# A change to a kernel

A Trainium2 kernel in raw Bass. Each change is traced through the code before it is run; then its result is given, and at the end why.

## The inputs

From the reference program:

~~~python
D_MODEL = 2048
BATCH = 1
SEQ = 512
DEPTH = 2
W_CONV = D_MODEL // 2
HEAD_DIM = 64
N_Q_HEADS = (D_MODEL // 2) // HEAD_DIM
N_KV_HEADS = N_Q_HEADS // 4
GQA_GROUP = N_Q_HEADS // N_KV_HEADS
W_ATT = N_Q_HEADS * HEAD_DIM
W_KV = N_KV_HEADS * HEAD_DIM
W_MIX = W_CONV + W_ATT
IN_SPLITS = [W_CONV, W_CONV, W_CONV, W_ATT, W_KV, W_KV, W_ATT]
W_IN = sum(IN_SPLITS)
CONV_WIDTH = 31
CONV_PAD = CONV_WIDTH // 2
WINDOW = 128
BLK = 128
NUM_BUCKETS = 32
MAX_DISTANCE = 128
PLE_DIM = 256
EPS = 1e-6
NEG = -1e30
DEPTH_2 = 1
N_MIXERS = 3
NORM_EPS = 1e-6
NEG_INF = -1e30
TINY = 1e-30
Q_BLOCK = 128
N_BUCKETS = 32
BUCKET_MAX_DIST = 2048
N_BIAS_HEADS = 16
LRU_WIDTH = D_MODEL
LRU_BLOCKS = 8
LRU_BLOCK_W = LRU_WIDTH // LRU_BLOCKS
CONV_W = 4
LRU_C = 8.0
DIL_PATTERNS = ((128, 1), (512, 4), (2048, 16))
N_DIL = len(DIL_PATTERNS)
DIL_HEADS = 16
DIL_HEAD_DIM = 64
DIL_WIDTH = DIL_HEADS * DIL_HEAD_DIM
DIL_IN_COLS = N_DIL * 3 * DIL_WIDTH + DIL_WIDTH
NSA_HEADS = 16
WIN = 512
def setup_inputs(seed=0):
    out = dict(first_inputs(seed))
    for name, value in second_inputs(seed + 1).items():
        if name != "x":
            out[name + "_2"] = value
    return out
def setup_inputs(seed=0):
    import zlib
    import numpy as np
    out = dict(_drawn_inputs(seed))
    spreads = {}
    factors = {'norm_g': 5.199,
     'conv_b': 3.633,
     'cln_g': 6.242,
     'cln_b': 6.936,
     'sink': 8.0,
     'pe_g': 15.867,
     'a_b_r_2': 40.429,
     'a_b_i_2': 8.0,
     'a_conv_b_2': 2.743}
    for name, (base, spread) in spreads.items():
        noise = np.random.default_rng([zlib.crc32(name.encode()), seed]).standard_normal(out[name].shape)
        drawn = base * np.exp(spread * noise) if base else spread * noise
        out[name] = jnp.asarray(drawn.astype(out[name].dtype))
    for name, factor in factors.items():
        out[name] = (out[name] * factor).astype(out[name].dtype)
    return out
~~~

## The kernel

This version passes the check below. Parts that the changes do not touch are left out, as marked.

~~~python
import concourse.bass as bass
from concourse import mybir
from contextlib import ExitStack, contextmanager
D = 2048
S = 512
P = 128
NT = D // P
DEPTH = 2
WC = D // 2
CT = WC // P
DH = 64
HQ, HKV, GQ = 16, 4, 4
TAPS = 31
MID = TAPS // 2
BLK = 128
NB = S // BLK
PK = 2
TAPS2 = 4
EPS = 1e-6
NEG = -1e30
LRU_C = 8.0
UT = 8
UW = UT * P
RING = 4
WARM = 4
LOW_PARTS = 4
A_U, KV_U, Z_U, OUT_U, PE_U, PG_U = 48, 8, 32, 32, 4, 32
# ... lines 28 to 33 left out
LAYER_U = PG0 + PG_U
GROUPS = 8
GROUP_U = 5
# ... lines 37 to 41 left out
WG0 = WP0 + 4
UNITS = WG0 + 32
N_KV, N_Z, N_OUT, N_PG, LAYER_N = 24, 28, 44, 60, 76
NB0 = DEPTH * LAYER_N
PAIRS = HQ // 2 * NB
BLOCKS = (1, 2, 0, 3)
Z_STEPS = 3 * CT + 1
Z_CUTS = [0, 8] + [8 + 31 * t + k for t in range(CT) for k in (10, 20, 31)]
UNITS_AT = [[u for u in range(Z_U) if Z_CUTS[s] <= u * UT + UT - 1 < Z_CUTS[s + 1]] for s in range(Z_STEPS)]
assert Z_CUTS[-1] == Z_U * UT
V_PEG, V_CB, V_LG, V_LB, V_SINK, V_CW = 0, 16, 24, 32, 40, 56
LV_W = V_CW + CT * TAPS
W_FG, W_PRE, W_POST, W_CB, W_BR, W_BI, W_LAM, W_CW = (16 * i for i in range(8))
W_NORM = W_CW + NT * TAPS2
V2_W = W_NORM + (DEPTH + 1) * NT
A_STEPS = TAPS + 4
LAYER_STEPS = CT * A_STEPS + 200
class Steps:
    def __init__(self, eng, sem):
        self.eng, self.sem, self.base, self.n = eng, sem, 0, 0
    def did(self, ins):
        ins.then_inc(self.sem, 1)
        self.n += 1
    def settle(self, back=0):
        self.eng.wait_ge(self.sem, self.base + (self.n - back))
    @contextmanager
    def loop(self, lo, hi, per):
        base, n = self.base, self.n
        with self.eng.Fori(lo, hi) as i:
            self.base, self.n = base + (i * per + (n - lo * per) if per else n), 0
            yield i
            assert self.n == per, (self.n, per)
        self.base, self.n = base, n + per * (hi - lo)
def keys_of(b):
    lo = max(0, b - 1)
    return lo, min(NB, b + 2) - lo
HB = BLK // 2
def near_keys(b, half):
    q = b * BLK + half * HB
    return max(0, q - BLK), min(S, q + HB + BLK)
VALUE_STEPS = (((1, 0, 320), (3, 320, 512), (3, 256, 320), (2, 128, 448), (0, 0, 192)),
# ... lines 83 to 89 left out
HB = BLK // 2
TURN_ORDER = [(b, hh, m) for hh in range(2) for b in (0, 3) for m in range(2)] +              [(b, hh, m) for hh in range(2) for b in (1, 2) for m in range(3)]
def queries_of(kb):
    lo, n = keys_of(kb)
    return (0, 2, 5, 8)[kb], lo, n
def build(nc, x, pin, lvec, vec2, relb, onehot, band, eye, w, out):
    F, R32 = mybir.dt.float32, mybir.dt.float32r
    ACT, ALU = mybir.ActivationFunctionType, mybir.AluOpType
    ctx = ExitStack()
    with ctx:
        def sb(name, cols, dt=F):
            return ctx.enter_context(nc.sbuf_tensor(name, [P, cols], dt))
        def sem(name):
            return ctx.enter_context(nc.semaphore(name))
        def tl(buf, t):
            return buf[:, bass.ds(t * S, S)]
        H = sb("H", NT * S)
        AR = 0
        PT = 2
        VT, KT, QT = 4, 6, 8
        XC = 8
        XH = sb("XH", NT * S, R32)
        XL = sb("XL", NT * S, R32)
        raw = sb("raw", RING * UW)
        WH = sb("WH", RING * UW, R32)
        WL = sb("WL", RING * UW, R32)
        Y = sb("Y", NT * S)
        a2 = sb("a2", 6 * S)
        T = sb("T", 6 * S)
        acc = sb("acc", S)
        rs = sb("rs", S)
# ... lines 121 to 130 left out
        XCH, XCL = (XCH0, XCH1), (XCL0, XCL1)
        PH, PL = (nc.alloc_sbuf_tensor_at(n, [P, PK * S], R32, offset=nc.lookup_mloc(a2).addr + (1 + i) * PK * S * 4)
                  for i, n in enumerate(("PH", "PL")))
        SPLIT = nc.alloc_sbuf_tensor_at("SPLIT", [P, 2 * S], R32, offset=nc.lookup_mloc(T).addr + 4 * S * 4)
        banks = [ctx.enter_context(nc.psum_tensor(n, [P, S], F))
                 for n in ("acc0", "acc1", "att", "stat", "sc0", "sc1", "tr0", "tr1")]
        G, VB, N, SC, TR = banks[0:2], banks[2], banks[3], banks[4:6], banks[6:8]
        FOUR = banks[4:8]
        OUT_BANKS = (FOUR[0], FOUR[1], G[0], G[1])
        TRIO = (G[0], G[1], SC[0])
        QUAD = (G[0], G[1], SC[0], SC[1])
        E_BANKS = (SC[0], SC[1], G[0], G[1])
        def e_tile(t):
            return tl(T, 2 + t) if t < 4 else tl(a2, t - 4) if t < 6 else tl(Y, t - 6)
        NEAR = slice(BLK - 1, 3 * BLK)
        X_LEAD = 11
        def sum_part(k, low):
            if k >= 4 * DEPTH:
                return tl(PL if low else PH, k - 4 * DEPTH)
            return tl(SPLIT, low)
        def whole_sum(k):
            return (TR[1] if k == 4 * DEPTH + 1 else VB)[:, :]
        X_PARTS = ((0, 1), (1, 2), (2, 4), (4, 6), (6, 8), (8, 10), (10, 12), (12, 16))
        TXT = (H, nc.alloc_sbuf_tensor_at("TX1", [P, 10 * BLK], F, offset=nc.lookup_mloc(Y).addr + 15 * S * 4))
        TXW = (NT * S, 10 * BLK)
        TX = [TXT[0][:, 0:10 * BLK], TXT[1][:, :]]
        assert nc.lookup_mloc(a2).addr == nc.lookup_mloc(Y).addr + NT * S * 4
        def pbuf(b, hh):
            if b in (1, 2):
                c = (10 + 3 * hh if b == 1 else 6 + 3 * hh) * BLK
                return (H if b == 1 else a2)[:, c:c + 3 * BLK]
            if b == 3 and hh:
                return acc[:, 0:2 * BLK]
            c = (18 + 2 * hh if b == 0 else 22) * BLK
            return a2[:, c:c + 2 * BLK]
        def turned(kb, hh):
            o, _, n = queries_of(kb)
            return TX[hh][:, o * BLK:(o + n) * BLK]
        def turned_of(b, hh):
            lo, n = keys_of(b)
            o = queries_of(lo)[0] + b - queries_of(lo)[1]
            return TX[hh].rearrange("p (j q) -> p j q", q=BLK)[:, o:o + 2 * n - 1:2, :]
        def turn_place(b, hh):
            if b in (0, 3):
                return (TR[0], TR[1]), 4 * hh + 2 * (b == 3)
            return ((SC[0], SC[1]), (VB, N))[hh], 3 * (b == 2)
        def turned_of_both(b, far, hh, r):
            place = lambda b: queries_of(keys_of(b)[0])[0] + b - queries_of(keys_of(b)[0])[1]
            o, far_o, n = place(b), place(far), keys_of(b)[1]
            return bass.AP(TXT[hh], o * BLK + r * HB, [[TXW[hh], P], [(far_o - o) * BLK, 2], [2 * BLK, n], [1, HB]])
        def sbank(b, hh):
            if b in (1, 2):
                return (SC, (VB, N))[b - 1][hh][:, 0:3 * BLK]
            c = 0 if b == 0 else 2 * BLK
            return TR[hh][:, c:c + 2 * BLK]
        h_spill = nc.dram_tensor("h_spill", [P, NT * S], F).ap()
        line_dram = nc.dram_tensor("bias_line", [HQ, S], F)
        bias_dram = nc.dram_tensor("bias_band", [HQ, P, 3 * BLK], F).ap()
        raw_in = [sem(f"raw_in{s}") for s in range(RING)]
        wh_ready = sem("wh_ready")
        wl_ready = sem("wl_ready")
        w_used = sem("w_used")
# ... lines 193 to 207 left out
        tile_out = sem("tile_out")
# ... lines 209 to 232 left out
        ln_th = sem("ln_th")
        vtr_done = sem("vtr_done")
        v_ready = sem("v_ready")
        z_th = sem("z_th")
        scores_done = sem("scores_done")
        scores_taken = sem("scores_taken")
        exp_done = sem("exp_done")
        probs_ready = sem("probs_ready")
        tr_done = sem("tr_done")
        pt_ready = sem("pt_ready")
        pv_done = sem("pv_done")
        att_ready = sem("att_ready")
        att_far = sem("att_far")
        ph_ready = sem("ph_ready")
        pl_ready = sem("pl_ready")
        e_done = sem("e_done")
        e_out = sem("e_out")
        esq_ready = sem("esq_ready")
        esum_ready = sem("esum_ready")
        g_th = sem("g_th")
        fvar_ready = sem("fvar_ready")
        xc_ready = sem("xc_ready")
        xch_ready = sem("xch_ready")
        xcl_ready = sem("xcl_ready")
        gt_th = sem("gt_th")
        ri_taken = sem("ri_taken")
        la_ready = sem("la_ready")
        lru_exp = sem("lru_exp")
        var_ready = sem("var_ready")
        lru_root = sem("lru_root")
        y2_ready = sem("y2_ready")
        osq_ready = sem("osq_ready")
        osum_ready = sem("osum_ready")
        h_copied = sem("h_copied")
        h2_ready = sem("h2_ready")
        wg_th = sem("wg_th")
        o_ready = sem("o_ready")
        dve_chain = sem("dve_chain")
        block = ctx.enter_context(nc.Block())
        @block.sync
        def _(sp):
            def load(v, s):
                sp.dma_start(raw[:, s * UW:(s + 1) * UW],
                             w[bass.ds(v, 1)].rearrange("a p n -> (a p) n")).then_inc(raw_in[s], 16)
            def units(first, lo, hi, order=(0, 1, 2, 3)):
                with sp.Fori(0, (hi - lo) // RING) as i:
                    for s in range(RING):
                        sp.wait_ge(wl_ready, first + (i * RING + (lo + s + 1)))
                        load(first + (i * RING + (lo + order[s] + RING)), s)
            def pair_units(first, lo, hi):
                units(first, lo, hi, (0, 2, 1, 3))
            def gate_order(g):
                return (0, 1, 2, 3, 4) if g == 0 else (1, 0, 2, 3, 4)
            def h_dma(c, store, first=False):
                part = slice(c * 4 * S, (c + 1) * 4 * S)
                if store:
                    sp.dma_start(h_spill[:, part], H[:, part]).then_inc(h_out[c], 16)
                else:
                    sp.dma_start(H[:, part], x[:, part] if first else h_spill[:, part]).then_inc(h_in[c], 16)
            def load_bias(t):
                c = 3 * S
                sp.dma_start(a2[:, c:c + 6 * BLK].rearrange("p (g k) -> p g k", g=2),
                             bias_dram[2 * t:2 * t + 2].rearrange("g q k -> q g k")).then_inc(bias_in, 16)
            def load_x(c):
                part = slice(X_PARTS[c][0] * S, X_PARTS[c][1] * S)
                sp.dma_start(H[:, part], x[:, part]).then_inc(x_in[c], 16)
            def load_half(v, s, h, done):
                sp.dma_start(raw[:, s * UW + h * UW // 2:s * UW + (h + 1) * UW // 2],
                             w[v][:, h * UW // 2:(h + 1) * UW // 2]).then_inc(done, 16)
            load_half(0, 0, 0, lead_in[0])
            load_x(0)
            load_half(2, 1, 0, lead_in[1])
            load_x(1)
# ... lines 306 to 320 left out
            for s in range(RING):
                sp.wait_ge(wl_ready, s + 1)
                load(RING + s, s)
            for ly in range(DEPTH):
# ... lines 325 to 367 left out
            for n in range(GROUPS * GROUP_U):
                sp.wait_ge(wl_ready, RG0 - RING + n + 1)
                load(RG0 + n // GROUP_U * GROUP_U + gate_order(n // GROUP_U)[n % GROUP_U], n % RING)
            pair_units(B0, WO0 - RING - B0, WO0 - B0)
# ... lines 372 to 389 left out
        def _(pool):
            def lows(lo, hi):
                with pool.Fori(lo // RING, hi // RING) as i:
                    for s in range(RING):
                        pool.wait_ge(wh_ready, i * RING + (s + 1))
                        for k in range(LOW_PARTS):
                            c = slice(s * UW + k * UW // LOW_PARTS, s * UW + (k + 1) * UW // LOW_PARTS)
                            part = pool.tensor_tensor(WL[:, c], raw[:, c], WH[:, c].bitcast(F), ALU.subtract)
                        part.then_inc(wl_ready, 1)
            def low_part(s, k):
                c = slice(s * UW + k * UW // LOW_PARTS, s * UW + (k + 1) * UW // LOW_PARTS)
                return pool.tensor_tensor(WL[:, c], raw[:, c], WH[:, c].bitcast(F), ALU.subtract)
            for pair in range(2):
                for k in range(LOW_PARTS):
                    for b in range(2):
                        s = 2 * pair + b
                        if pair == 0 and k < LOW_PARTS // 2:
                            pool.wait_ge(lead_high, b + 1)
                        else:
                            pool.wait_ge(wh_ready, s + 1)
                        part = low_part(s, k)
                        if k < LOW_PARTS - 1:
                            part.then_inc(lead_low, 1)
                        else:
                            part.then_inc(wl_ready, 1)
            lows(RING, UNITS)
        @block.scalar
        def _(act):
            def high(s):
                c = slice(s * UW, (s + 1) * UW)
                act.activation(WH[:, c], raw[:, c], ACT.Copy).then_inc(wh_ready, 1)
            def prep(first, v):
                act.wait_ge(raw_in[v % RING], first * (16 // RING) + 16 * (v // RING + 2))
                act.wait_ge(w_used, first + (v + 1))
                high(v % RING)
            def prep_loop(first, lo, n, i, per):
                act.wait_ge(raw_in[n % RING], first * (16 // RING) + (i * (16 * per // RING) + 16 * ((lo + n) // RING + 2)))
                act.wait_ge(w_used, first + (i * per + (lo + n + 1)))
                high(n % RING)
            def preps(first, lo, hi):
                with act.Fori(0, (hi - lo) // RING) as i:
                    for s in range(RING):
                        prep_loop(first, lo, s, i, RING)
            def xhigh(t, src, scale=1.0):
                act.activation(tl(XH, t), src, ACT.Copy, scale=scale).then_inc(xh_ready, 1)
            def root(dst, count, mean):
                act.wait_ge(stat_done, count)
                act.activation(dst, N[:, :], ACT.Sqrt, bias=eps[:, 0:1], scale=mean).then_inc(root_ready, 1)
            def split_high(k):
                act.activation(sum_part(k, 0), whole_sum(k), ACT.Copy).then_inc(sum_high, 1)
            def norm_col(n, t):
                return v2[:, bass.ds(n * NT + (W_NORM + t), 1)]
# ... lines 442 to 444 left out
            def half_high(s, h):
                c = slice(s * UW + h * UW // 2, s * UW + (h + 1) * UW // 2)
                act.wait_ge(raw_in[s] if h else lead_in[s], 16)
                act.activation(WH[:, c], raw[:, c], ACT.Copy).then_inc(wh_ready if h else lead_high, 1)
            half_high(0, 0)
            act.wait_ge(vec2_in, 16)
            def first_square(t):
                if t >= 3:
                    act.wait_ge(hsum_ready, t - 2)
                act.activation(tl(T, 3 + t % 3), tl(H, t), ACT.Square).then_inc(hsq_ready, 1)
            def first_high(s):
                act.wait_ge(raw_in[s], 16)
                high(s)
# ... lines 458 to 478 left out
            for ly in range(DEPTH):
                u0 = ly * LAYER_U
                n0 = ly * LAYER_N
                def glu_tanh(i, h):
                    act.wait_ge(tile_out, n0 + (i * 6 + (3 * h + 1 + 2)))
                    act.activation(tl(T, h), tl(T, h), ACT.Tanh).then_inc(glu_th, 1)
                def channel(i, h):
                    for k in range(6):
                        prep_loop(u0, A0, 6 * h + k, i, 12)
                        if k == 2:
                            glu_tanh(i, h)
# ... lines 490 to 519 left out
                def values_out(j):
                    act.wait_ge(vtr_done, ly * 2 + (j + 1))
                    act.activation(H[:, VT * S:(VT + 2) * S].rearrange("p (t c) -> p t c", t=NB)[:, :, j * P:(j + 1) * P],
                                   TR[j][:, :].rearrange("p (t c) -> p t c", t=NB), ACT.Copy).then_inc(v_ready, 1)
                def exps(t):
                    st = sm[:, 24 * (t % 2):24 * (t % 2) + 24]
                    for c, b in enumerate(BLOCKS):
                        for hh in range(2):
                            k = 4 * hh + c
                            act.wait_ge(scores_taken, ly * (2 * PAIRS) + (2 * NB * t + 2 * c + hh + 1))
                            act.activation(pbuf(b, hh), pbuf(b, hh), ACT.Exp, scale=-1.0, bias=st[:, k:k + 1],
                                           accum_out=st[:, 8 + k:9 + k])
                    for hh in range(2):
                        sink = act.activation(st[:, 16 + 4 * hh:20 + 4 * hh], st[:, 4 * hh:4 * hh + 4], ACT.Exp,
                                              bias=der[:, 2 * t + hh:2 * t + hh + 1])
                    sink.then_inc(exp_done, 1)
                def far_out(t):
                    act.wait_ge(pv_done, ly * CT + (t + 1))
                    act.activation(tl(Y, CT + t), TR[1][:, :], ACT.Copy).then_inc(att_far, 1)
                def probs_out(t):
                    base = (ly * CT + t) * 3
                    for n, (first, second) in enumerate(((0, 3), (1, 2))):
                        for hh in range(2):
                            act.wait_ge(tr_done, base + (n and n + hh) + 1)
                            bank, to = turn_place(first, hh)
                            blocks = keys_of(first)[1]
                            for r in range(2):
                                act.activation(turned_of_both(first, second, hh, r),
                                               bank[r][:, to * HB:(to + 2 * blocks) * HB].rearrange("p (b k q) -> p b k q", b=2, q=HB),
                                               ACT.Copy).then_inc(pt_ready, 1)
# ... lines 550 to 602 left out
                def gate(t):
                    act.wait_ge(tile_out, n0 + (N_PG + t + 1 + 2))
                    act.activation(tl(T, t % 2), tl(T, t % 2), ACT.Tanh).then_inc(g_th, 1)
                def square(t):
                    act.wait_ge(h_ready, ly * NT + (t + 1))
                    act.wait_ge(hsum_ready, ly * NT + (NT + t - 1))
                    act.activation(tl(T, 2 + t % 2), tl(H, t), ACT.Square).then_inc(hsq_ready, 1)
                    if ly == DEPTH - 1:
                        if t:
                            act.wait_ge(fsum_ready, t)
                        act.activation(tl(T, 5), tl(H, t), ACT.Square,
                                       scale=v2[:, W_FG + t:W_FG + t + 1]).then_inc(fsq_ready, 1)
# ... lines 615 to 617 left out
                for t in range(2, NT):
# ... lines 619 to 624 left out
                    if t < NT - 1:
                        prep(u0, PG0 + 2 * t + 1)
                act.wait_ge(w_used, u0 + LAYER_U)
                prep(u0, PG0 + 2 * NT - 1)
                for k in range(UT, UT + 3):
# ... lines 630 to 634 left out
            def xc_high(g):
                for m in range(2):
                    act.wait_ge(xc_ready, 2 * g + m + 1)
                    act.activation(tl(XCH[g % 2], m), tl(Y, 2 * g + m), ACT.Copy).then_inc(xch_ready, 1)
# ... lines 639 to 647 left out
            act.wait_ge(fvar_ready, 1)
            act.activation(rs[:, :], tl(T, 4), ACT.Sqrt, bias=eps[:, 0:1], scale=1.0 / D).then_inc(root_ready, 1)
            preps(B0, 4, 16)
            act.wait_ge(lam_ready, 1)
# ... lines 652 to 657 left out
            for g in range(GROUPS):
                k = RG0 - B0 + GROUP_U * g
                def gate_tanh(m):
                    act.wait_ge(tile_out, NB0 + 16 + 2 * g + m + 1 + 2)
                    act.activation(tl(T, 2 + m), tl(T, m), ACT.Tanh).then_inc(gt_th, 1)
                if g == 0:
# ... lines 664 to 699 left out
            def osquares(lo, hi):
                with act.Fori(lo, hi) as i:
                    for j in range(2):
                        prep_loop(B0, WO0 - B0, 2 * j, i, 4)
                        prep_loop(B0, WO0 - B0, 2 * j + 1, i, 4)
                        act.wait_ge(tile_out, i * 2 + (NB0 + 32 + j + 1))
                        act.activation(tl(T, j), G[j][:, :], ACT.Square).then_inc(osq_ready, 1)
# ... lines 707 to 717 left out
            def e_evict(t):
                if t % 4 == 3:
                    prep(B0, WP0 - B0 + t // 4)
                else:
                    act.wait_ge(e_done, DEPTH * 12 + (t // 4 * 3 + t % 4 + 1))
                if t == 4:
                    act.wait_ge(pl_ready, DEPTH + 1)
                if t >= 6:
                    act.wait_ge(h2_ready, t - 5)
                act.activation(e_tile(t), E_BANKS[t % 4][:, :], ACT.Copy, scale=0.5).then_inc(e_out, 1)
            def h2_high(t):
                act.wait_ge(h2_ready, t + 1)
                if t % 2 == 0:
                    xhigh(t, TR[t // 2 % 2][:, :])
                    act.activation(tl(H, t), TR[t // 2 % 2][:, :], ACT.Copy).then_inc(h_copied, 1)
                else:
                    xhigh(t, tl(H, t))
# ... lines 735 to 743 left out
            def wgate(first, j, i=0):
                act.wait_ge(tile_out, i * 2 + (NB0 + 48 + first + j + 1 + 2))
                act.activation(tl(T, j), tl(T, j), ACT.Tanh).then_inc(wg_th, 1)
# ... lines 747 to 762 left out
        def _(dve):
            chain = Steps(dve, dve_chain)
            did, settle = chain.did, chain.settle
            def col(v, c):
                return v[:, bass.ds(c, 1)]
            def stt(out_, in0, scalar, in1, op0, op1):
                return dve.scalar_tensor_tensor(out_, in0, scalar, in1, op0, op1)
            def xlow(t, src, count, scale=1.0):
                dve.wait_ge(xh_ready, count)
                stt(tl(XL, t), src, scale, tl(XH, t).bitcast(F), ALU.mult, ALU.subtract).then_inc(xl_ready, 1)
            def split_low(k):
                dve.wait_ge(sum_high, k + 1)
                dve.tensor_tensor(sum_part(k, 1), whole_sum(k), sum_part(k, 0).bitcast(F), ALU.subtract).then_inc(sum_low, 1)
            def inv_rms(dst, count):
                dve.wait_ge(root_ready, count)
                did(dve.reciprocal(dst, dst))
# ... lines 779 to 786 left out
            def first_sum(t):
                dve.wait_ge(hsq_ready, t + 1)
                part = sums2[t % 2]
                if t < 2:
                    dve.tensor_copy(part[:, :], tl(T, 3 + t % 3)).then_inc(hsum_ready, 1)
                elif t < NT - 1:
                    dve.wait_ge(hsum_ready, t - 1)
                    dve.tensor_tensor(part[:, :], part[:, :], tl(T, 3 + t % 3), ALU.add).then_inc(hsum_ready, 1)
                else:
                    dve.wait_ge(hsum_ready, t - 1)
                    did(dve.tensor_tensor(rs[:, :], part[:, :], tl(T, 3 + t % 3), ALU.add))
# ... lines 798 to 806 left out
            for ly in range(DEPTH):
# ... lines 808 to 810 left out
                def taken(n):
                    dve.wait_ge(w_used, u0 + n)
# ... lines 813 to 867 left out
                for j in range(2):
                    if j:
                        split_low(4 * ly + 1)
                    taken(KV0 + 2 * j + 2)
                    dve.tensor_tensor(tl(H, KT + j), G[j][:, :], rs[:, :], ALU.mult).then_inc(tile_out, 1)
                dve.wait_ge(stat_done, ly * 4 + 2)
                did(dve.tensor_scalar(tl(T, 4), N[:, :], 1.0 / WC, None, ALU.mult))
# ... lines 875 to 894 left out
                def values(j):
                    taken(KV0 + 4 + 2 * j + 2)
                    dve.tensor_tensor(tl(H, PT + j), G[j][:, :], rs[:, :], ALU.mult).then_inc(tile_out, 1)
                values(0)
                sinks = lv[:, V_SINK:V_SINK + HQ]
# ... lines 900 to 903 left out
                def ln(t):
                    settle()
                    did(stt(tl(Y, t), tl(Y, t), lv[:, V_LG + t:V_LG + t + 1], tl(T, 4), ALU.mult, ALU.mult))
                    settle()
                    dve.tensor_scalar(tl(Y, t), tl(Y, t), lv[:, V_LB + t:V_LB + t + 1], 0.5, ALU.add,
                                      ALU.mult).then_inc(ln_ready, 1)
                def swish(t):
                    dve.wait_ge(ln_th, ly * CT + (t + 1))
                    did(stt(tl(Y, t), tl(T, 5), 1.0, tl(Y, t), ALU.add, ALU.mult))
                def scores(t):
                    st = sm[:, 24 * (t % 2):24 * (t % 2) + 24]
                    dve.wait_ge(bias_in, ly * (16 * CT) + 16 * (t + 1))
                    for c, b in enumerate(BLOCKS):
                        n = keys_of(b)[1] * BLK
                        for hh in range(2):
                            k = 4 * hh + c
                            h = V_SINK + 2 * t + hh
                            off = 3 * S + hh * 3 * BLK + (BLK if b == 0 else 0)
                            dve.wait_ge(scores_done, ly * (2 * PAIRS) + (2 * NB * t + (2 * c + 2 if c < 2 else 2 * NB)))
                            dve.tensor_tensor_reduce(pbuf(b, hh), sbank(b, hh), a2[:, off:off + n], 1.0,
                                                     lv[:, h:h + 1], ALU.add, ALU.min, st[:, k:k + 1]).then_inc(scores_taken, 1)
                def finish(t):
# ... lines 926 to 931 left out
                    for hh in range(2):
                        for c in (2, 3):
                            k = 8 + 4 * hh + c
                            pb = pbuf(BLOCKS[c], hh)
                            dve.tensor_scalar(pb, pb, st[:, k:k + 1], None, ALU.mult).then_inc(probs_ready, 1)
                    for c in (0, 1):
                        for hh in range(2):
                            k = 8 + 4 * hh + c
                            pb = pbuf(BLOCKS[c], hh)
                            dve.tensor_scalar(pb, pb, st[:, k:k + 1], None, ALU.mult).then_inc(probs_ready, 1)
                def att_out(t):
                    dve.wait_ge(pv_done, ly * CT + (t + 1))
                    dve.tensor_copy(tl(H, QT + t), TR[0][:, :]).then_inc(att_ready, 1)
                def silu(j):
                    dve.wait_ge(z_th, ly * NT + (j + 1))
                    did(stt(tl(T, j % 2), tl(T, 2 + j % 2), 1.0, tl(T, j % 2), ALU.add, ALU.mult))
                    if j >= CT:
                        dve.wait_ge(att_ready, ly * CT + (j - CT + 1))
                        dve.wait_ge(att_far, ly * CT + (j - CT + 1))
                        did(dve.tensor_tensor(tl(H, QT + j - CT), tl(H, QT + j - CT), tl(Y, j), ALU.add))
                    settle()
                    dve.tensor_tensor(tl(Y, j), tl(Y, j) if j < CT else tl(H, QT + j - CT), tl(T, j % 2),
                                      ALU.mult).then_inc(y_ready, 1)
                for n, ended in enumerate(UNITS_AT):
                    for u in ended:
# ... lines 957 to 962 left out
                        else:
                            if j < CT:
                                swish(j)
                            taken(Z0 + 2 * j + 2)
                            stt(tl(T, j % 2), G[j % 2][:, :], 0.5, rs[:, :], ALU.mult, ALU.mult).then_inc(tile_out, 1)
                        if u == Z_U - 2:
                            for t in range(CT):
# ... lines 970 to 980 left out
                def add_out(i, j):
                    t = i * 4 + j
                    for c in range(4):
                        dve.wait_ge(h_in[c], ly * 16 + 16)
                    taken(i * 8 + (OUT0 + j // 2 * 4 + 3 + j % 2))
                    dve.tensor_tensor(tl(H, t), tl(H, t), OUT_BANKS[j][:, :], ALU.add).then_inc(tile_out, 1)
# ... lines 987 to 1006 left out
                def halve(t):
                    taken(PG0 + 2 * t + 2)
                    dve.tensor_scalar(tl(T, t % 2), QUAD[t % 4][:, :], 0.5, None, ALU.mult).then_inc(tile_out, 1)
                def scaled(t):
                    if t:
                        dve.wait_ge(h_ready, ly * NT + t)
                    did(stt(es[:, :], tl(Y, t), lv[:, V_PEG + t:V_PEG + t + 1], ers[:, :], ALU.mult, ALU.mult))
                def gated(t):
                    dve.wait_ge(g_th, ly * NT + (t + 1))
                    settle()
                    did(stt(es[:, :], tl(T, t % 2), 1.0, es[:, :], ALU.add, ALU.mult))
                    settle()
                    dve.tensor_tensor(tl(H, t), tl(H, t), es[:, :], ALU.add).then_inc(h_ready, 1)
# ... lines 1020 to 1033 left out
                def next_low(t):
                    xlow(t, tl(H, t), x0 + (3 * NT + t + 1), col(v2, ly * NT + (W_NORM + NT + t)))
# ... lines 1036 to 1080 left out
            def conv_loop(lo, hi):
                with chain.loop(lo, hi, 4 * (TAPS2 - 1)) as i:
                    for j in range(4):
                        t = i * 4 + j
                        dve.wait_ge(w_used, i * 8 + (XB0 + (2 * j + 2 if j else 3)))
                        dve.tensor_tensor(tl(T, j % 2), QUAD[j][:, :], rs[:, :], ALU.mult).then_inc(tile_out, 1)
                        dve.wait_ge(tile_out, i * 4 + (NB0 + j + 1 + 2))
                        y = tl(Y, t)
                        did(dve.tensor_scalar(y, tl(T, j % 2), col(v2, t * TAPS2 + (W_CW + TAPS2 - 1)), col(v2, t + W_CB),
# ... lines 1090 to 1099 left out
            def xc_low(g):
                for m in range(2):
                    dve.wait_ge(xch_ready, 2 * g + m + 1)
                    dve.tensor_tensor(tl(XCL[g % 2], m), tl(Y, 2 * g + m), tl(XCH[g % 2], m).bitcast(F),
                                      ALU.subtract).then_inc(xcl_ready, 1)
# ... lines 1105 to 1121 left out
            TERMS = 9
# ... lines 1123 to 1138 left out
            for g in range(GROUPS):
                y = lambda m: tl(Y, 2 * g + m)
                u = RG0 + GROUP_U * g
                def halved(m):
                    dve.wait_ge(w_used, u + (3 if m == 0 else 5))
                    stt(tl(T, m), G[m][:, :], 0.5, rs[:, :], ALU.mult, ALU.mult).then_inc(tile_out, 1)
                def silu(m):
                    dve.wait_ge(gt_th, 2 * g + m + 1)
                    did(stt(tl(T, 2 + m), tl(T, 2 + m), 1.0, tl(T, m), ALU.add, ALU.mult))
                def gate_scan(m):
                    dve.tensor_tensor(y(m), ti(m), tl(T, 2 + m), ALU.mult).then_inc(y2_ready, 1)
# ... lines 1150 to 1155 left out
                for m in range(2):
                    stt(y(m), ti(m), 1.0, y(m), ALU.add, ALU.mult).then_inc(la_ready, 1)
                halved(0)
                dve.wait_ge(lru_exp, 6 * g + 6)
                for m in range(2):
                    stt(la(m), ti(m), 1.0, la(m), ALU.add, ALU.mult).then_inc(var_ready, 1)
                silu(0)
                dve.wait_ge(la_ready, 4 * g + 4)
# ... lines 1164 to 1181 left out
            for t in range(UT, NT):
                xlow(t, tl(Y, t), xb + NT + t + 1)
            def otile(t, j, bank, first=False, last=False, wait_all=True):
                for c in range(4) if wait_all else (0,):
                    dve.wait_ge(h_in[c], DEPTH * 16 + 16)
                did(stt(tl(H, t), tl(H, t), col(v2, t + W_FG), rs1, ALU.mult, ALU.mult))
                dve.wait_ge(osq_ready, t + 1)
                if first:
                    dve.tensor_copy(VB[:, :], tl(T, j)).then_inc(osum_ready, 1)
                else:
                    dst = acc if last else VB
                    dve.tensor_tensor(dst[:, :], VB[:, :], tl(T, j), ALU.add).then_inc(osum_ready, 1)
                dve.tensor_scalar(tl(Y, t), bank[:, :], col(v2, t + W_POST), None, ALU.mult).then_inc(tile_out, 1)
                dve.wait_ge(osum_ready, t + 1)
            def oloop(lo, hi):
                with chain.loop(lo, hi, 2) as i:
                    for j in range(2):
                        otile(i * 2 + j, j, G[j])
            for j in range(2):
                otile(j, j, SC[j], first=j == 0, wait_all=False)
            oloop(1, 4)
            dve.wait_ge(ph_ready, DEPTH + 1)
# ... lines 1204 to 1208 left out
            LAG = 3
            def h2_low(t):
                if t % 2 == 0:
                    dve.wait_ge(h_copied, t // 2 + 1)
                xlow(t, TR[t // 2 % 2][:, :] if t % 2 == 0 else tl(H, t), xb + 2 * NT + t + 1)
            for t in range(NT):
                if t:
                    dve.wait_ge(h2_ready, t)
                did(dve.tensor_tensor(VB[:, :], tl(H, t), N[:, :], ALU.mult))
                if t >= LAG:
                    h2_low(t - LAG)
                if t >= 4 and t % 2 == 0:
                    dve.wait_ge(h_copied, t // 2 - 1)
                    dve.wait_ge(xl_ready, xb + 2 * NT + t - LAG)
                settle()
                dst = TR[t // 2 % 2][:, :] if t % 2 == 0 else tl(H, t)
                dve.tensor_tensor(dst, VB[:, :], tl(Y, t), ALU.add).then_inc(h2_ready, 1)
            for t in range(NT - LAG, NT):
                h2_low(t)
            did(dve.reciprocal(N[:, :], N[:, :]))
            settle()
            did(dve.tensor_copy(rs[:, :], N[:, :]))
            dve.wait_ge(h2_ready, NT)
            dve.wait_ge(xl_ready, xb + 3 * NT)
            dve.wait_ge(e_out, DEPTH * NT + NT)
            settle()
            def wtile(t, j, bank, used, e):
                did(dve.tensor_tensor(tl(H, t), tl(H, t), N[:, :], ALU.mult))
                dve.wait_ge(w_used, used)
                stt(tl(T, j), bank[:, :], 0.5, rs[:, :], ALU.mult, ALU.mult).then_inc(tile_out, 1)
                dve.wait_ge(wg_th, t + 1)
                did(stt(tl(T, j), tl(T, j), 1.0, e, ALU.add, ALU.mult))
                settle()
                dve.tensor_tensor(tl(H, t), tl(H, t), tl(T, j), ALU.add).then_inc(o_ready, 1)
            for t in range(6):
                wtile(t, t % 2, SC[t] if t < 2 else G[t % 2], WG0 + (3 + t if t < 2 else 2 * t + 2), e_tile(t))
            with chain.loop(3, NT // 2 - 1, 4) as i:
                for j in range(2):
                    wtile(i * 2 + j, j, G[j], i * 4 + (WG0 + 2 * j + 2), tl(Y, i * 2 + (j - 6)))
            wtile(NT - 2, 0, G[0], UNITS - 2, e_tile(NT - 2))
            halves = [slice(h * S // 2, (h + 1) * S // 2) for h in range(2)]
            hl, tt, el = tl(H, NT - 1), tl(T, 1), e_tile(NT - 1)
            did(dve.tensor_tensor(hl, hl, N[:, :], ALU.mult))
            dve.wait_ge(w_used, UNITS)
            for c in halves:
                stt(tt[:, c], G[1][:, c], 0.5, rs[:, c], ALU.mult, ALU.mult).then_inc(tile_out, 1)
            for h, c in enumerate(halves):
                dve.wait_ge(wg_th, NT + h)
                did(stt(tt[:, c], tt[:, c], 1.0, el[:, c], ALU.add, ALU.mult))
            for h, c in enumerate(halves):
                settle(1 - h)
                dve.tensor_tensor(hl[:, c], hl[:, c], tt[:, c], ALU.add).then_inc(o_ready, 1)
        @block.tensor
        def _(pe):
            def three(bank, s, wt, xh, xl, first, last):
                c = slice(s * UW + wt * P, s * UW + (wt + 1) * P)
                pe.matmul(bank, WH[:, c], xh, start=first, stop=False)
                pe.matmul(bank, WH[:, c], xl, start=False, stop=False)
                return pe.matmul(bank, WL[:, c], xh, start=False, stop=last)
            def unit(u, s, half, bank, x_first=None):
                pe.wait_ge(wl_ready, u + 1)
                for k in range(UT):
                    kt = half * UT + k
                    if x_first is not None:
                        pe.wait_ge(xl_ready, x_first + (kt + 1))
                    last = three(bank[:, :], s, k, tl(XH, kt), tl(XL, kt), kt == 0, kt == NT - 1)
                last.then_inc(w_used, 1)
            def pair_unit(u, s, half, two, x_first):
                pe.wait_ge(wl_ready, u + 2)
                for k in range(UT):
                    kt = half * UT + k
                    first, final = kt == 0, kt == NT - 1
                    if x_first is not None:
                        pe.wait_ge(xh_ready, x_first + (kt + 1))
                    cols = [slice((s + b) * UW + k * P, (s + b) * UW + (k + 1) * P) for b in range(2)]
                    for b in range(2):
                        pe.matmul(two[b][:, :], WH[:, cols[b]], tl(XH, kt), start=first, stop=False)
                    for b in range(2):
                        pe.matmul(two[b][:, :], WL[:, cols[b]], tl(XH, kt), start=False, stop=False)
                    if x_first is not None:
                        pe.wait_ge(xl_ready, x_first + (kt + 1))
                    for b in range(2):
                        low = pe.matmul(two[b][:, :], WH[:, cols[b]], tl(XL, kt), start=False, stop=final)
                        if k == UT - 1:
                            low.then_inc(w_used, 1)
            def tile(n, u, s, bank, x_first=None):
                pe.wait_ge(tile_out, n + 1)
                unit(u, s, 0, bank, x_first)
                unit(u + 1, s + 1, 1, bank, x_first)
            def two_tiles(n, u, x_first):
                tile(n, u, 0, G[0], x_first)
                tile(n + 1, u + 2, 2, G[1])
            def tiles(n, u, x_first, count, lo=0):
                with pe.Fori(lo, count // 2) as i:
                    two_tiles(n + i * 2, u + i * 4, x_first)
            def quad_tile(n, u, j, x_first=None):
                pe.wait_ge(tile_out, n + (j - 1))
                unit(u + 2 * j, 2 * j % RING, 0, QUAD[j], x_first)
                unit(u + (2 * j + 1), (2 * j + 1) % RING, 1, QUAD[j], x_first)
            def quads(n, u, lo, hi=NT // 4):
                with pe.Fori(lo, hi) as i:
                    for j in range(4):
                        quad_tile(n + i * 4, u + i * 8, j)
            def whole_stat():
                pe.matmul(N[:, :], ones[:, :].bitcast(F), acc[:, :], start=True, stop=True).then_inc(stat_done, 1)
            def stat(k, to=N):
                pe.wait_ge(sum_low, k + 1)
                pe.matmul(to[:, :], ones[:, :], sum_part(k, 0), start=True, stop=False)
                pe.matmul(to[:, :], ones[:, :], sum_part(k, 1), start=False, stop=True).then_inc(stat_done, 1)
# ... lines 1318 to 1320 left out
            def embed(first, n, sums, to=FOUR):
                for t in range(NT):
                    j, c = t // 4, t % 4
                    if c == 0:
                        pe.wait_ge(wl_ready, first + (j + 1))
                    if t >= 4:
                        pe.wait_ge(e_out, n * NT + (t - 3))
                    elif sums is not None and t >= 2:
                        pe.wait_ge(tile_out, NB0 + 48 + t - 1)
                    for k in range(PK):
                        last = three(to[c][:, :], j, PK * c + k, tl(PH, k), tl(PL, k), k == 0, k == PK - 1)
                    last.then_inc(e_done if c < 3 else w_used, 1)
                    if t == 1 and sums is not None:
                        pe.wait_ge(osum_ready, sums)
                        whole_stat()
            def lead_pair(half):
                for k in range(UT):
# ... lines 1338 to 1340 left out
                    cols = [slice((2 * half + b) * UW + k * P, (2 * half + b) * UW + (k + 1) * P) for b in range(2)]
                    pe.wait_ge(xh_ready, kt + 1)
                    for b in range(2):
                        if k == 0 or (half == 0 and k == UT // 2):
# ... lines 1345 to 1349 left out
                    for b in range(2):
                        if new and part < LOW_PARTS - 1:
                            pe.wait_ge(lead_low, half * 2 * (LOW_PARTS - 1) + 2 * part + b + 1)
                        elif new:
                            pe.wait_ge(wl_ready, half * 2 + b + 1)
                        pe.matmul(G[b][:, :], WL[:, cols[b]], tl(XH, kt), start=False, stop=False)
                    pe.wait_ge(xl_ready, kt + 1)
                    for b in range(2):
                        last = pe.matmul(G[b][:, :], WH[:, cols[b]], tl(XL, kt), start=False, stop=final)
                        if k == UT - 1:
                            last.then_inc(w_used, 1)
            for ly in range(DEPTH):
                u0 = ly * LAYER_U
                n0 = ly * LAYER_N
                x0 = ly * (3 * NT)
                def a_tile(n, u, k, fresh=False):
                    if not fresh:
                        pe.wait_ge(tile_out, n)
                    unit(u, 2 * k % RING, 0, TRIO[k % 3])
                    unit(u + 1, (2 * k + 1) % RING, 1, TRIO[k % 3])
# ... lines 1370 to 1405 left out
                def turn_values():
                    pe.wait_ge(tile_out, n0 + (N_Z + 2))
                    for j in range(2):
                        for t in range(NB):
                            c = slice(t * P, (t + 1) * P)
                            last = pe.transpose(TR[j][:, c], tl(H, PT + j)[:, c], ident[:, :])
                        last.then_inc(vtr_done, 1)
                def scores(t):
                    for b in BLOCKS:
# ... lines 1415 to 1419 left out
                        for hh in range(2):
                            r = slice(hh * DH, (hh + 1) * DH)
                            for c in range(2):
                                k0, k1 = near_keys(b, c)
                                q0, o = b * BLK + c * HB, keys_of(b)[0] * BLK
                                last = pe.matmul(sbank(b, hh)[c * HB:(c + 1) * HB, k0 - o:k1 - o], tl(H, QT + t)[r, q0:q0 + HB],
                                                 tl(H, KT + t // GQ)[r, k0:k1], start=True, stop=True)
                            last.then_inc(scores_done, 1)
                def turn(t):
                    for n, (b, hh, m) in enumerate(TURN_ORDER):
                        if n in (0, 8):
                            pe.wait_ge(probs_ready, ly * (2 * PAIRS) + 2 * NB * t + (4 if n == 0 else 8))
                        bank, to = turn_place(b, hh)
                        for r in range(2):
                            rows = slice(r * HB, (r + 1) * HB)
                            last = pe.transpose(bank[r][:, (to + m) * HB:(to + m + 1) * HB],
                                                pbuf(b, hh)[rows, m * BLK:(m + 1) * BLK], ident[rows, rows])
                        if n in (7, 13, 19):
                            last.then_inc(tr_done, 1)
                def values(t):
                    pe.wait_ge(pt_ready, ly * (2 * PAIRS) + 2 * NB * (t + 1))
                    for n, both in enumerate(zip(*VALUE_STEPS)):
                        for r, (kb, q0, q1) in enumerate(both):
                            rows = slice(r * HB, (r + 1) * HB)
                            o = queries_of(kb)[1] * BLK
                            for hh in range(2):
                                v0 = VT * S + kb * 2 * P + (2 * (t // GQ) + hh) * DH
                                last = pe.matmul(TR[r][hh * DH:(hh + 1) * DH, q0:q1], H[rows, v0:v0 + DH],
                                                 turned(kb, hh)[rows, q0 - o:q1 - o], start=n == 0, stop=n == len(VALUE_STEPS[0]) - 1)
                    last.then_inc(pv_done, 1)
                for n in range(Z_STEPS):
                    for kt in range(Z_CUTS[n], Z_CUTS[n + 1]):
                        v, k = kt // UT, kt % UT
                        if kt % NT == 0:
                            pe.wait_ge(tile_out, n0 + (N_Z + kt // NT + 1))
                        if k == 0:
                            pe.wait_ge(wl_ready, u0 + (Z0 + v + 1))
                        last = three(G[kt // NT % 2][:, :], v % RING, k, tl(XH, kt % NT), tl(XL, kt % NT),
                                     kt % NT == 0, kt % NT == NT - 1)
                        if k == UT - 1:
                            last.then_inc(w_used, 1)
                        if kt == 2:
                            turn_values()
# ... lines 1463 to 1485 left out
            xb = DEPTH * 3 * NT
            pe.wait_ge(tile_out, NB0)
            pair_unit(XB0, 0, 0, QUAD[0:2], xb)
            pair_unit(XB0 + 2, 2, 1, QUAD[0:2], xb)
            stat(4 * DEPTH)
            pe.wait_ge(tile_out, NB0 + 1)
            unit(XB0 + 4, 0, 0, QUAD[2])
            stat(4 * DEPTH + 1, VB)
# ... lines 1494 to 1496 left out
            for g in range(GROUPS):
                u = RG0 + GROUP_U * g
                n = NB0 + 16 + 2 * g
                def gates(j):
                    if g == 0:
                        pe.wait_ge(tile_out, NB0 + 18)
                    else:
                        pe.wait_ge(ri_taken, 4 * g)
                    pe.wait_ge(wl_ready, u + j + 1)
                    pe.wait_ge(xcl_ready, 2 * g + 2)
                    for c in range(4):
                        for q in range(2):
                            last = three(FOUR[c][:, :], (u + j) % RING, 2 * c + q, tl(XCH[g % 2], q), tl(XCL[g % 2], q), q == 0, q == 1)
                    last.then_inc(w_used, 1)
                def half_tile(j, m, h):
                    if h == 0:
                        pe.wait_ge(tile_out, n + m + 1 - (2 if g == 0 else 0))
                    unit(u + j, (u + j) % RING, h, G[m])
                if g == 0:
                    half_tile(0, 0, 0)
                    gates(1)
                else:
                    gates(0)
                    half_tile(1, 0, 0)
                half_tile(2, 0, 1)
                half_tile(3, 1, 0)
                half_tile(4, 1, 1)
            pe.wait_ge(ri_taken, 4 * GROUPS)
            pair_unit(WO0, 0, 0, SC, xb + NT)
            pair_unit(WO0 + 2, 2, 1, SC, xb + NT)
            for j in range(2):
                pe.wait_ge(tile_out, NB0 + 34)
                unit(WO0 + 4 + 2 * j, 0 + 2 * j, 0, G[j])
                unit(WO0 + 5 + 2 * j, 1 + 2 * j, 1, G[j])
            tiles(NB0 + 32, WO0, None, NT, 2)
            pe.wait_ge(pl_ready, DEPTH + 1)
            embed(WP0, DEPTH, NT, E_BANKS)
            pe.wait_ge(e_out, DEPTH * NT + NT - 2)
            pair_unit(WG0, 0, 0, SC, xb + 2 * NT)
            pair_unit(WG0 + 2, 2, 1, SC, xb + 2 * NT)
            for j in range(2):
                pe.wait_ge(e_out, DEPTH * NT + NT - 1 + j)
                unit(WG0 + 4 + 2 * j, 2 * j, 0, G[j])
                unit(WG0 + 5 + 2 * j, 1 + 2 * j, 1, G[j])
            tiles(NB0 + 48, WG0, None, NT, 2)
def units_of(a):
    k, n = a.shape
    return a.reshape(k // P, P, n // P, P).transpose(2, 1, 0, 3).reshape(n // P, P, 2, UW).transpose(0, 2, 1, 3).reshape(-1, P, UW)
def embed_units(a):
    return a.reshape(PK, P, 4, 4, P).transpose(2, 1, 3, 0, 4).reshape(4, P, UW)
def gate_units(r, i):
    import numpy as np
    both = np.stack([r, i], 1)
    return both.reshape(8, 2, 2, P, 2, P).transpose(0, 3, 1, 4, 2, 5).reshape(8, P, UW)
def heads(a, axis):
    import numpy as np
    shape = list(a.shape)
    b = np.moveaxis(a, axis, 0).reshape(2, 2, GQ, DH, -1).swapaxes(1, 2).reshape(shape[axis], -1)
    return np.moveaxis(b.reshape([shape[axis]] + shape[:axis] + shape[axis + 1:]), 0, axis)
def pairs(a):
    return a.reshape(*a.shape[:-1], 2, 2, GQ).swapaxes(-1, -2).reshape(a.shape)
def columns(a):
    return a.reshape(-1, P).T
def wide(a):
    return a.T.reshape(-1, P, a.shape[0]).transpose(1, 0, 2).reshape(P, -1)
def distance_tables():
    import numpy as np
    buckets, far = 32, 128
    rel = np.arange(-2 * BLK + 1, 2 * BLK)
    half = buckets // 2
    n = np.abs(rel)
    exact = half // 2
    large = exact + (np.log(np.maximum(n, 1) / exact) / np.log(far / exact) * (half - exact)).astype(np.int32)
    bucket = (rel > 0) * half + np.where(n < exact, n, np.minimum(large, half - 1))
    inside = n <= BLK
    onehot = np.zeros((buckets, S), np.float32)
    onehot[bucket[inside], np.nonzero(inside)[0]] = 1.0
    band = np.full((HQ, S), NEG, np.float32)
    band[:, np.nonzero(inside)[0]] = 0.0
    return onehot, band
def kernel(**inputs):
# ... lines 1578 to 1618 left out
    args = [nc.dram_tensor(f"in_{k}", v.shape, mybir.dt.float32, kind="ExternalInput").ap() for k, v in arrays.items()]
    out = nc.dram_tensor("out", (P, NT * S), mybir.dt.float32, kind="ExternalOutput").ap()
# ... lines 1621 to 1625 left out
~~~

## The check

Each version is built for the chip and then run in the instruction-level simulator with its race detector on. The run must end, and the outputs must be finite and agree with the reference within bounds. A version can fail by a data race, a semaphore race, a deadlock, NaN or inf, wrong values, a read of memory that it has not written, or a refusal by the build. The simulator fills memory that was never written with NaN and refuses most reads of bytes that still belong to an earlier tile.

## Change 1, to the kernel above

~~~diff
--- before.py
+++ after.py
@@ -266,6 +266,7 @@
         h_copied = sem("h_copied")
         h2_ready = sem("h2_ready")
         wg_th = sem("wg_th")
+        half_done = sem("half_done")
         o_ready = sem("o_ready")
         dve_chain = sem("dve_chain")
         block = ctx.enter_context(nc.Block())
@@ -1249,14 +1250,15 @@
             halves = [slice(h * S // 2, (h + 1) * S // 2) for h in range(2)]
             hl, tt, el = tl(H, NT - 1), tl(T, 1), e_tile(NT - 1)
             did(dve.tensor_tensor(hl, hl, N[:, :], ALU.mult))
-            dve.wait_ge(w_used, UNITS)
-            for c in halves:
-                stt(tt[:, c], G[1][:, c], 0.5, rs[:, c], ALU.mult, ALU.mult).then_inc(tile_out, 1)
             for h, c in enumerate(halves):
+                if h:
+                    dve.wait_ge(w_used, UNITS)
+                else:
+                    dve.wait_ge(half_done, 1)
+                stt(tt[:, c], (G[1], SC[0])[h][:, c], 0.5, rs[:, c], ALU.mult, ALU.mult).then_inc(tile_out, 1)
                 dve.wait_ge(wg_th, NT + h)
                 did(stt(tt[:, c], tt[:, c], 1.0, el[:, c], ALU.add, ALU.mult))
-            for h, c in enumerate(halves):
-                settle(1 - h)
+                settle()
                 dve.tensor_tensor(hl[:, c], hl[:, c], tt[:, c], ALU.add).then_inc(o_ready, 1)
         @block.tensor
         def _(pe):
@@ -1538,7 +1540,17 @@
                 pe.wait_ge(e_out, DEPTH * NT + NT - 1 + j)
                 unit(WG0 + 4 + 2 * j, 2 * j, 0, G[j])
                 unit(WG0 + 5 + 2 * j, 1 + 2 * j, 1, G[j])
-            tiles(NB0 + 48, WG0, None, NT, 2)
+            tiles(NB0 + 48, WG0, None, NT - 2, 2)
+            tile(NB0 + 48 + NT - 2, UNITS - 4, 0, G[0])
+            pe.wait_ge(tile_out, NB0 + 48 + NT)
+            pe.wait_ge(wl_ready, UNITS)
+            for h in range(2):
+                c = slice(h * S // 2, (h + 1) * S // 2)
+                for kt in range(NT):
+                    last = three((G[1], SC[0])[h][:, c], 2 + kt // UT, kt % UT, tl(XH, kt)[:, c], tl(XL, kt)[:, c], kt == 0, kt == NT - 1)
+                    if h and kt == UT - 1:
+                        last.then_inc(w_used, 1)
+                last.then_inc(w_used if h else half_done, 1)
 def units_of(a):
     k, n = a.shape
     return a.reshape(k // P, P, n // P, P).transpose(2, 1, 0, 3).reshape(n // P, P, 2, UW).transpose(0, 2, 1, 3).reshape(-1, P, UW)
~~~

### Trace

1. Hunks in order.
   - Hunk 1 adds semaphore `half_done`.
   - Hunk 2 (DVE tail, tile 15) merges three loops over `halves` into one. Half 0 waits `half_done` 1 and reads `G[1][:, 0:256]`. Half 1 waits `w_used` UNITS and reads `SC[0][:, 256:512]`. `settle(1 - h)` becomes `settle()`.
   - Hunk 3 (PE tail) shortens `tiles(...)` to `NT - 2` and writes tile 14 out as `tile(NB0 + 48 + NT - 2, UNITS - 4, 0, G[0])`. Tile 15 becomes two 256-column groups, in G[1] and SC[0], with increments on `half_done` and `w_used`.

2. Semaphore `half_done`. It has one increment, on the last matmul of h=0, and one wait, for 1. No loop repeats either, so no other increment can meet the wait. The printed semaphores stay under the 256 on the core, of which some are reserved, though some declarations are left out.

3. PE loop bounds. `tiles` runs `Fori(lo, count // 2)`. Before, it ran 2..7, tiles 4 to 15. Now `NT - 2` = 14 gives 2..6. The first trip, i=2, runs tiles 4 and 5 from unit WG0+8. A middle trip, i=4, runs tiles 8 and 9 from WG0+16. The last, i=6, runs tiles 12 and 13 from WG0+24 to WG0+27. UNITS = WG0+32, so UNITS-4 = WG0+28, tile 14's first unit, in slots 0 and 1. Tile 15 owns WG0+30 and WG0+31. The new code reads slots `2 + kt // UT`: slot 2 for kt 0..7 and slot 3 for kt 8..15. The slots and `kt % UT` match the old `unit` calls.

4. Are the bank waits still right? ACT's `wgate` waits `NB0 + 48 + first + j + 1 + 2`, so after `wtile(t)` reads its bank `tile_out` is NB0+48+t+3. Tile 14's wait is n+1 = NB0+48+15, met when `wtile(12)` has read G[0]. Tile 15 waits `NB0 + 48 + NT` = NB0+48+16, met when `wtile(13)` has read G[1]. That is the old value for tile 15 too.

5. Is SC[0] free when h=1 starts? Its last users are `e_evict(12)` on ACT and then `wtile(0)` on DVE. The first is covered by `pe.wait_ge(e_out, DEPTH * NT + NT - 2)` before the SC pair units. The second raised `tile_out` to NB0+48+3, far below the 16 already waited for. Tiles 2 to 14 use only G, so nothing touches SC[0] between. The access is closed.

6. Can PE and DVE meet in a bank? While DVE reads G[1] for half 0, PE writes SC[0]. These are `banks[1]` and `banks[4]`, separate banks. DVE reads SC[0] only after `w_used` UNITS. The Trainium skill's PSUM page says colliding accesses are judged per bank and quadrant. The chosen split avoids exactly that; two halves in G[1] would not have.

7. Accumulation. The same page says a first matmul clears the written bits over the whole bank, on the quadrants that it writes. Each half has its own bank and exactly one start at kt 0, so no open group loses its bits. DVE reads only the columns its group wrote: 0:256 of G[1] and 256:512 of SC[0]. The unwritten columns of each bank for this tile are never read.

8. `w_used` counts. After tile 14 the count is UNITS-2, which `wtile(NT - 2, ...)` waits for. h=0 adds nothing. h=1 adds one at kt=7 and one at kt=15, reaching UNITS only when everything is finished. Could `if h and kt == UT - 1` release slot 2 too early? By then h=0 has read both slots and h=1 has finished with slot 2. The printed prep rule for the final unit needs only UNITS-4, so no printed ACT prep depends on the moved increments. The total is unchanged.

9. `half_done` as a completion signal. It sits on the final h=0 matmul. The TensorE page states that matmuls complete in program order and that engine-attached increments mark completion, so all 48 matmuls into G[1] have landed when DVE passes.

10. Weights and activations. `pe.wait_ge(wl_ready, UNITS)` covers both slots, where the old code waited UNITS-1 and then UNITS. Can it starve? Unit UNITS-1 is prepared once `w_used` reaches UNITS-4, which tile 13 supplies before PE arrives. XH and XL are complete before tile 15: the `pair_unit` calls that open the WG section wait `xh_ready` and `xl_ready` up to all 16 tiles.

11. Operands. `tl(XH, kt)[:, c]` is a unit-step 256-column slice in the same R32 type as WH and XL. Output and moving operand both have 256 columns, and each output stays inside 2 KiB. DVE's `stt` has one PSUM tensor and one SBUF tensor, as before.

12. DVE chain. The `hl * N` multiply is one counted step and half 0's second `stt` the next. `settle()` waits for both, so the add sees finished `hl` and `tt[:, 0:256]`. Half 1 writes `tt[:, 256:512]`, disjoint from half 0's reads, then settles again before its add. The old `settle(1 - h)` allowed one outstanding step; the new wait is stricter. `rs` and `N` were settled well before.

13. Does interleaving deadlock with ACT? Previously DVE raised `tile_out` twice before waiting for `wg_th`. Now it raises once, to NB0+48+18, and waits `wg_th` for NT. An ACT tail that waited for NB0+48+19 before its first half tanh would hang. The ACT lines for tile 15 are left out, so they cannot be decided. What is printed is DVE waiting `NT + h`, one tanh per half, and the general `wgate` offset giving NB0+48+18 for tile 15's first increment. Nothing printed shows a joint wait.

14. If ACT handles each half on its own count, half 0's tanh touches `T(1)[:, 0:256]` while DVE is held at `wg_th`, and half 1's follows DVE's second increment. `o_ready` still rises twice, in the same order, each after its own half is added. The store's lines are left out; the printed counts it could use are unchanged.

15. Weighing. No printed line gives a race, a wrong count or an illegal operand. The riskiest new access is PE writing `SC[0][:, 256:512]`, closed by `pe.wait_ge(tile_out, NB0 + 48 + NT)`. The residual doubt is the unseen ACT wait in step 13, which would show as a hang. The forecast is that the version passes.

Verdict before the run: it passes the check (chance of passing: 88 in 100).

### Result

The version passed the check. It also gave the right result on a Trainium2 chip.

## Why change 1 passed

A near version failed with a data race:

~~~text
PsumBankConflict: PSUM bank conflict (core 0): DVE READ(acc1) and the earlier PE WRITE(acc1) both use PSUM bank 1, partitions 0-31, and nothing orders them: the earlier instruction is PE instruction #12125 and engine DVE is only synchronized with PE instructions through #12106.
Prior Instruction I-18516 :  PE Matmult out=[dt.float32@acc1_set+256:[[512, 128], [1, 256]]] in=[dt.float32r@XH_set+3328:[[8192, 128], [1, 256]], dt.float32r@WH_set+2816:[[4096, 128], [1, 128]]] start_tensor_calc=False stop_tensor_calc=False tile_size=(128, 128) tile_position=(0, 0) 
[cut]
~~~

From that version to this one:

~~~diff
--- before.py
+++ after.py
@@ -1256,5 +1256,5 @@
                 else:
                     dve.wait_ge(half_done, 1)
-                stt(tt[:, c], G[1][:, c], 0.5, rs[:, c], ALU.mult, ALU.mult).then_inc(tile_out, 1)
+                stt(tt[:, c], (G[1], SC[0])[h][:, c], 0.5, rs[:, c], ALU.mult, ALU.mult).then_inc(tile_out, 1)
                 dve.wait_ge(wg_th, NT + h)
                 did(stt(tt[:, c], tt[:, c], 1.0, el[:, c], ALU.add, ALU.mult))
@@ -1548,5 +1548,5 @@
                 c = slice(h * S // 2, (h + 1) * S // 2)
                 for kt in range(NT):
-                    last = three(G[1][:, c], 2 + kt // UT, kt % UT, tl(XH, kt)[:, c], tl(XL, kt)[:, c], kt == 0, kt == NT - 1)
+                    last = three((G[1], SC[0])[h][:, c], 2 + kt // UT, kt % UT, tl(XH, kt)[:, c], tl(XL, kt)[:, c], kt == 0, kt == NT - 1)
                     if h and kt == UT - 1:
                         last.then_inc(w_used, 1)
~~~

The weakest place is the overlap this change creates: the DVE works on half 0 while the PE still multiplies half 1. In both versions `dve.wait_ge(half_done, 1)` orders the DVE only behind half 0's 48 matmuls. What keeps the passing version right is `(G[1], SC[0])[h]` in both the `stt` and the `three` call. It puts half 1 in another bank, read only after `dve.wait_ge(w_used, UNITS)`.

The near version had `G[1][:, c]` in both lines. Its message names a PE write of `acc1_set+256` with `XH_set+3328` (6·512+256) and `WH_set+2816` (2·1024+6·128). That is h=1, kt=6, slot 2. The DVE was synchronized through PE #12106, and #12125 is 19 later, which is 6·3+1, the first matmul of kt=6. So #12106 is half 0's last matmul, which carries `half_done`. The DVE read is likely half 0's `stt`, since its instruction is not printed.

The columns 0:256 and 256:512 are disjoint. The deciding rule, in the message and in the Trainium skill's PSUM page, is that a conflict goes by bank and partitions, not by address.

SC[0] is free by then: `e_out` and `pe.wait_ge(tile_out, NB0 + 48 + NT)` cover its earlier readers.

The trace in hindsight. The forecast was right, and step 6 decided it: it names two halves in G[1] as the fault avoided, which the near version's run confirms. Step 12 is false in "the new wait is stricter". Old `settle(1)` followed three counted steps and waited for the first two. New `settle()` follows two and waits for the same two, and for half 1 both versions wait for all three. Steps 13 and 14 rested on left-out ACT and store lines. The pass settles step 13's doubt about a joint wait on `tile_out` and step 14's about the order of tanh and store, as far as the check goes; the chip also gave the right result.

To carry over. When a PSUM result is split so that one engine reads the first part while TensorE still writes the rest, check that the parts lie in different banks (or quadrants), because disjoint columns of one bank still conflict.
